# Weight hi/lo split buffers moved from a rotating tile pool to one hand-indexed SBUF tile, with a column offset for the Strassen-style pair parts

A Trainium2 kernel in Tile, reviewed for correctness before it was run.

## The reference

~~~python
import jax, jax.numpy as jnp
from jax import lax
import numpy as np
D_MODEL = 1024
BATCH = 1
SEQ = 512
DEPTH = 2
MEM_LEN = 256
GRID_W = 64
Q_BLOCK = 128
EPS = 1e-6
ATTN_HEADS = 8
ATTN_KV_HEADS = 2
HEAD_DIM = 64
ATTN_Q_W = ATTN_HEADS * HEAD_DIM
ATTN_KV_W = ATTN_KV_HEADS * HEAD_DIM
ROPE_THETA = 10000.0
GMLP_W = 512
GMLP_GROUPS = 4
GMLP_GROUP_W = GMLP_W // GMLP_GROUPS
GMLP_CHUNK = 128
LRU_W = 512
LRU_HEADS = 8
LRU_HEAD_W = LRU_W // LRU_HEADS
CONV_W = 4
LRU_C = 8.0
N_DIR = 2
N_BRANCH = 3
XATTN_HEADS = 4
XATTN_HEAD_DIM = D_MODEL // XATTN_HEADS
D_FF = 2816
MIX_IN_W = ATTN_Q_W + 2 * ATTN_KV_W + 2 * GMLP_W + 2 * LRU_W + N_BRANCH * D_MODEL
MIX_IN_SPLITS = (
    ATTN_Q_W,
    ATTN_Q_W + ATTN_KV_W,
    ATTN_Q_W + 2 * ATTN_KV_W,
    ATTN_Q_W + 2 * ATTN_KV_W + GMLP_W,
    ATTN_Q_W + 2 * ATTN_KV_W + 2 * GMLP_W,
    ATTN_Q_W + 2 * ATTN_KV_W + 2 * GMLP_W + LRU_W,
    ATTN_Q_W + 2 * ATTN_KV_W + 2 * GMLP_W + 2 * LRU_W,
)
kernel_name = "hybrid_gated_parallel_encoder"
def rms_norm(x, g):
    xf = x.astype(jnp.float32)
    y = xf * lax.rsqrt(jnp.mean(xf * xf, axis=-1, keepdims=True) + EPS)
    return (y * g.astype(jnp.float32)).astype(x.dtype)
def swiglu(h, w_in, w_out):
    a, b = jnp.split(h @ w_in, 2, axis=-1)
    return (jax.nn.silu(a) * b) @ w_out
def axial_rope_tables(seq_len):
    rows = seq_len // GRID_W
    row = jnp.repeat(jnp.arange(rows), GRID_W).astype(jnp.float32)
    col = jnp.tile(jnp.arange(GRID_W), rows).astype(jnp.float32)
    n_freq = HEAD_DIM // 4
    inv_freq = ROPE_THETA ** (-jnp.arange(n_freq, dtype=jnp.float32) / n_freq)
    ang_r = row[:, None] * inv_freq[None, :]
    ang_c = col[:, None] * inv_freq[None, :]
    return (jnp.cos(ang_r), jnp.sin(ang_r), jnp.cos(ang_c), jnp.sin(ang_c))
def _rotate(x, cos, sin):
    x1, x2 = jnp.split(x, 2, axis=-1)
    c = cos[:, None, :]
    s = sin[:, None, :]
    return jnp.concatenate([x1 * c - x2 * s, x2 * c + x1 * s], axis=-1)
def apply_axial_rope(x, tabs):
    cos_r, sin_r, cos_c, sin_c = tabs
    xf = x.astype(jnp.float32)
    x_row, x_col = jnp.split(xf, 2, axis=-1)
    out = jnp.concatenate([_rotate(x_row, cos_r, sin_r), _rotate(x_col, cos_c, sin_c)], axis=-1)
    return out.astype(x.dtype)
def gqa_block_attention(q, k, v):
    b, s, _, _ = q.shape
    nb = s // Q_BLOCK
    grp = ATTN_HEADS // ATTN_KV_HEADS
    qb = q.reshape(b, nb, Q_BLOCK, ATTN_KV_HEADS, grp, HEAD_DIM).transpose(1, 0, 2, 3, 4, 5)
    scale = HEAD_DIM ** -0.5
    def one_block(qi):
        sc = jnp.einsum('bqkgd,bskd->bkgqs', qi, k).astype(jnp.float32) * scale
        p = jax.nn.softmax(sc, axis=-1).astype(v.dtype)
        return jnp.einsum('bkgqs,bskd->bqkgd', p, v)
    o = lax.map(one_block, qb)
    return o.transpose(1, 0, 2, 3, 4, 5).reshape(b, s, ATTN_Q_W)
def gmlp_branch(u, v, v_norm, ws, bs):
    b, s, _ = u.shape
    nc = s // GMLP_CHUNK
    u = jax.nn.gelu(u)
    v = rms_norm(jax.nn.gelu(v), v_norm)
    vc = v.reshape(b, nc, GMLP_CHUNK, GMLP_GROUPS, GMLP_GROUP_W)
    sv = jnp.einsum('gpq,bcqgd->bcpgd', ws, vc) + bs.T[:, :, None]
    return u * sv.reshape(b, s, GMLP_W)
def depthwise_conv_centred(x, w, bias):
    out = lax.conv_general_dilated(
        x, w[:, None, :], window_strides=(1,),
        padding=[(CONV_W // 2, CONV_W - 1 - CONV_W // 2)],
        dimension_numbers=('NWC', 'WIO', 'NWC'),
        feature_group_count=x.shape[-1])
    return out + bias
def block_diag(x, w, bias):
    b, s, _ = x.shape
    y = jnp.einsum('bshi,hio->bsho', x.reshape(b, s, LRU_HEADS, LRU_HEAD_W), w)
    return y.reshape(b, s, LRU_W) + bias
def rg_lru(x, wa, ba, wi, bi, lam, reverse):
    r = jax.nn.sigmoid(block_diag(x, wa, ba).astype(jnp.float32))
    i = jax.nn.sigmoid(block_diag(x, wi, bi).astype(jnp.float32))
    log_a = -LRU_C * r * jax.nn.softplus(-lam.astype(jnp.float32))
    a = jnp.exp(log_a)
    bx = jnp.sqrt(-jnp.expm1(2.0 * log_a)) * (i * x.astype(jnp.float32))
    def combine(e1, e2):
        a1, b1 = e1
        a2, b2 = e2
        return a1 * a2, a2 * b1 + b2
    _, h = lax.associative_scan(combine, (a, bx), axis=1, reverse=reverse)
    return h.astype(x.dtype)
def lru_branch(xl, yl, conv_w, conv_b, wa, ba, wi, bi, lam):
    xc = depthwise_conv_centred(xl, conv_w, conv_b)
    h = (rg_lru(xc, wa[0], ba[0], wi[0], bi[0], lam[0], False)
         + rg_lru(xc, wa[1], ba[1], wi[1], bi[1], lam[1], True))
    return h * jax.nn.gelu(yl)
def cross_attention(h, mem_n, wq, wkv, wo):
    b, s, _ = h.shape
    m = mem_n.shape[1]
    q = (h @ wq).reshape(b, s, XATTN_HEADS, XATTN_HEAD_DIM)
    k, v = jnp.split(mem_n @ wkv, 2, axis=-1)
    k = k.reshape(b, m, XATTN_HEADS, XATTN_HEAD_DIM)
    v = v.reshape(b, m, XATTN_HEADS, XATTN_HEAD_DIM)
    sc = jnp.einsum('bqhd,bmhd->bhqm', q, k).astype(jnp.float32) * (XATTN_HEAD_DIM ** -0.5)
    p = jax.nn.softmax(sc, axis=-1).astype(v.dtype)
    o = jnp.einsum('bhqm,bmhd->bqhd', p, v).reshape(b, s, D_MODEL)
    return o @ wo
def setup_inputs(seed: int = 0) -> dict:
    key = jax.random.key(seed)
    ks = iter(jax.random.split(key, 40))
    L = DEPTH
    def nrm(shape, scale):
        return jax.random.normal(next(ks), shape, jnp.float32) * scale
    def gain(shape):
        return 1.0 + nrm(shape, 0.01)
    x = nrm((BATCH, SEQ, D_MODEL), 1.0)
    mem = nrm((BATCH, MEM_LEN, D_MODEL), 1.0)
    ffn1_norm = gain((L, D_MODEL))
    ffn1_w_in = nrm((L, D_MODEL, 2 * D_FF), D_MODEL ** -0.5)
    ffn1_w_out = nrm((L, D_FF, D_MODEL), D_FF ** -0.5)
    mix_norm = gain((L, D_MODEL))
    w_mix_in = nrm((L, D_MODEL, MIX_IN_W), D_MODEL ** -0.5)
    b_gate = nrm((L, N_BRANCH * D_MODEL), 0.01)
    q_norm = gain((L, HEAD_DIM))
    k_norm = gain((L, HEAD_DIM))
    attn_up = nrm((L, ATTN_Q_W, D_MODEL), ATTN_Q_W ** -0.5)
    gmlp_v_norm = gain((L, GMLP_W))
    gmlp_ws = nrm((L, GMLP_GROUPS, GMLP_CHUNK, GMLP_CHUNK), 0.5 * GMLP_CHUNK ** -0.5)
    gmlp_bs = gain((L, GMLP_GROUPS, GMLP_CHUNK))
    gmlp_up = nrm((L, GMLP_W, D_MODEL), GMLP_W ** -0.5)
    lru_conv_w = nrm((L, CONV_W, LRU_W), CONV_W ** -0.5)
    lru_conv_b = nrm((L, LRU_W), 0.01)
    lru_wa = nrm((L, N_DIR, LRU_HEADS, LRU_HEAD_W, LRU_HEAD_W), LRU_HEAD_W ** -0.5)
    lru_ba = nrm((L, N_DIR, LRU_W), 0.01)
    lru_wi = nrm((L, N_DIR, LRU_HEADS, LRU_HEAD_W, LRU_HEAD_W), LRU_HEAD_W ** -0.5)
    lru_bi = nrm((L, N_DIR, LRU_W), 0.01)
    a_pow_c = jax.random.uniform(next(ks), (L, N_DIR, LRU_W), jnp.float32, 0.9, 0.999)
    a0 = a_pow_c ** (1.0 / LRU_C)
    lru_lambda = jnp.log(a0) - jnp.log1p(-a0)
    lru_up = nrm((L, LRU_W, D_MODEL), LRU_W ** -0.5)
    w_mix_out = nrm((L, D_MODEL, D_MODEL), D_MODEL ** -0.5)
    xattn_norm = gain((L, D_MODEL))
    mem_norm = gain((L, D_MODEL))
    xattn_wq = nrm((L, D_MODEL, D_MODEL), D_MODEL ** -0.5)
    xattn_wkv = nrm((L, D_MODEL, 2 * D_MODEL), D_MODEL ** -0.5)
    xattn_wo = nrm((L, D_MODEL, D_MODEL), D_MODEL ** -0.5)
    ffn2_norm = gain((L, D_MODEL))
    ffn2_w_in = nrm((L, D_MODEL, 2 * D_FF), D_MODEL ** -0.5)
    ffn2_w_out = nrm((L, D_FF, D_MODEL), D_FF ** -0.5)
    final_norm = gain((D_MODEL,))
    return {
        "x": x, "mem": mem,
        "ffn1_norm": ffn1_norm, "ffn1_w_in": ffn1_w_in, "ffn1_w_out": ffn1_w_out,
        "mix_norm": mix_norm, "w_mix_in": w_mix_in, "b_gate": b_gate,
        "q_norm": q_norm, "k_norm": k_norm, "attn_up": attn_up,
        "gmlp_v_norm": gmlp_v_norm, "gmlp_ws": gmlp_ws, "gmlp_bs": gmlp_bs, "gmlp_up": gmlp_up,
        "lru_conv_w": lru_conv_w, "lru_conv_b": lru_conv_b,
        "lru_wa": lru_wa, "lru_ba": lru_ba, "lru_wi": lru_wi, "lru_bi": lru_bi,
        "lru_lambda": lru_lambda, "lru_up": lru_up,
        "w_mix_out": w_mix_out,
        "xattn_norm": xattn_norm, "mem_norm": mem_norm,
        "xattn_wq": xattn_wq, "xattn_wkv": xattn_wkv, "xattn_wo": xattn_wo,
        "ffn2_norm": ffn2_norm, "ffn2_w_in": ffn2_w_in, "ffn2_w_out": ffn2_w_out,
        "final_norm": final_norm,
    }
def reference(x, mem, ffn1_norm, ffn1_w_in, ffn1_w_out, mix_norm, w_mix_in, b_gate,
              q_norm, k_norm, attn_up, gmlp_v_norm, gmlp_ws, gmlp_bs, gmlp_up,
              lru_conv_w, lru_conv_b, lru_wa, lru_ba, lru_wi, lru_bi, lru_lambda, lru_up,
              w_mix_out, xattn_norm, mem_norm, xattn_wq, xattn_wkv, xattn_wo,
              ffn2_norm, ffn2_w_in, ffn2_w_out, final_norm):
    b, s, _ = x.shape
    tabs = axial_rope_tables(s)
    for l in range(DEPTH):
        x = x + 0.5 * swiglu(rms_norm(x, ffn1_norm[l]), ffn1_w_in[l], ffn1_w_out[l])
        h = rms_norm(x, mix_norm[l])
        q, k, v, gu, gv, lx, ly, g = jnp.split(h @ w_mix_in[l], MIX_IN_SPLITS, axis=-1)
        q = apply_axial_rope(rms_norm(q.reshape(b, s, ATTN_HEADS, HEAD_DIM), q_norm[l]), tabs)
        k = apply_axial_rope(rms_norm(k.reshape(b, s, ATTN_KV_HEADS, HEAD_DIM), k_norm[l]), tabs)
        v = v.reshape(b, s, ATTN_KV_HEADS, HEAD_DIM)
        y_attn = gqa_block_attention(q, k, v) @ attn_up[l]
        y_gmlp = gmlp_branch(gu, gv, gmlp_v_norm[l], gmlp_ws[l], gmlp_bs[l]) @ gmlp_up[l]
        y_lru = lru_branch(lx, ly, lru_conv_w[l], lru_conv_b[l], lru_wa[l], lru_ba[l],
                           lru_wi[l], lru_bi[l], lru_lambda[l]) @ lru_up[l]
        gates = jax.nn.sigmoid((g + b_gate[l]).astype(jnp.float32)).astype(x.dtype)
        gates = gates.reshape(b, s, N_BRANCH, D_MODEL)
        merged = gates[:, :, 0] * y_attn + gates[:, :, 1] * y_gmlp + gates[:, :, 2] * y_lru
        x = x + merged @ w_mix_out[l]
        x = x + cross_attention(rms_norm(x, xattn_norm[l]), rms_norm(mem, mem_norm[l]),
                                xattn_wq[l], xattn_wkv[l], xattn_wo[l])
        x = x + 0.5 * swiglu(rms_norm(x, ffn2_norm[l]), ffn2_w_in[l], ffn2_w_out[l])
    return rms_norm(x, final_norm)
_first_inputs = setup_inputs
def setup_inputs(seed=0):
    import zlib
    import numpy as np
    out = dict(_first_inputs(seed))
    spreads = {}
    factors = {'ffn1_norm': 8.0,
     'mix_norm': 5.717,
     'b_gate': 8.0,
     'q_norm': 8.0,
     'k_norm': 8.0,
     'gmlp_v_norm': 8.0,
     'gmlp_bs': 8.0,
     'lru_ba': 8.0,
     'lru_bi': 8.0,
     'xattn_norm': 8.0,
     'mem_norm': 8.0,
     'ffn2_norm': 8.0,
     'final_norm': 5.482}
    for name, (base, spread) in spreads.items():
        noise = np.random.default_rng([zlib.crc32(name.encode()), seed]).standard_normal(out[name].shape)
        drawn = base * np.exp(spread * noise) if base else spread * noise
        out[name] = __import__('jax').numpy.asarray(drawn.astype(out[name].dtype))
    for name, factor in factors.items():
        out[name] = (out[name] * factor).astype(out[name].dtype)
    return out
_narrow_inputs = setup_inputs
def setup_inputs(seed=0):
    out = dict(_narrow_inputs(seed))
    wider = {'gmlp_v_norm': 4.54,
     'lru_conv_b': 3.01,
     'lru_ba': 3.3,
     'lru_bi': 3.01,
     'ffn2_norm': 4.04,
     'final_norm': 6.16}
    for name, times in wider.items():
        mean = out[name].mean()
        out[name] = (mean + times * (out[name] - mean)).astype(out[name].dtype)
    return out
_drawn_inputs = setup_inputs
def setup_inputs(seed=0):
    import zlib
    import numpy as np
    out = dict(_drawn_inputs(seed))
    spreads = {}
    factors = {}
    for name, (base, spread) in spreads.items():
        noise = np.random.default_rng([zlib.crc32(name.encode()), seed]).standard_normal(out[name].shape)
        drawn = base * np.exp(spread * noise) if base else spread * noise
        out[name] = __import__('jax').numpy.asarray(drawn.astype(out[name].dtype))
    for name, factor in factors.items():
        out[name] = (out[name] * factor).astype(out[name].dtype)
    return out
~~~

## The kernel before

This version passed the check below.

Parts that the change does not touch are left out, as marked.

~~~python
import numpy as np
import concourse.bass as bass
import concourse.tile as tile
from concourse import mybir
F32 = mybir.dt.float32
F32R = mybir.dt.float32r
I32 = mybir.dt.int32
AF = mybir.ActivationFunctionType
ALU = mybir.AluOpType
AX = mybir.AxisListType
PSUM = bass.MemoryType.PSUM
P = 128
D = 1024
KD = D // P
S = 512
NTT = S // P
L = 2
MEM = 256
NMT = MEM // P
EPS = 1e-6
D_FF = 2816
NJ = D_FF // P
FB = ((4, 0), (0, 3), (0, 3), (0, 3))
HD = 64
GRID_W = 64
MAGIC = float(0x5F3759DF)
Q0, K0, GU0, GV0, LX0, LY0, G0 = 0, 512, 768, 1280, 1792, 2304, 2816
NSTAGE = 2
NW = 4
LOOK = 3
HALF = 1024
NSLOT = 14
SPARE = 2
LAG_T = 2
LAG_V = 1
PC = {}
_c = 0
for _n, _w in (("ffn1", 8), ("mix", 8), ("xattn", 8), ("mem", 8), ("ffn2", 8), ("bg", 24),
               ("cw", 16), ("cb", 4), ("ba", 8), ("bi", 8), ("lam", 8), ("bs", 4), ("fin", 8)):
    PC[_n] = _c
    _c += _w
NPC = _c
ROW = 4 * HD + 512
NCONST = 128 + 2 * NTT * HD
PAD = 336
LAGS = ((2, 2), (1, 2))
def branch_order():
    o = []
    for br, lag in LAGS:
        for m in range(KD):
            o.append(("gate", br, m))
            if m % 2 == 1 and m >= lag:
                o.append(("up", br, (m - lag) // 2))
        o += [("up", br, c) for c in range((KD - lag) // 2, KD // 2)]
    o += [("gate", 0, m) for m in range(KD)]
    return o + [("up", 0, c) for c in range(KD // 2)]
BRANCH_ORDER = branch_order()
def plan():
    out = []
    def add(key, parts, make):
        out.append((key, parts, make))
    def block(name, l, k0, nk, cols, n):
        def make(w):
            a = w[name][l][k0 * P:(k0 + nk) * P].reshape(nk, P, -1)
            a = np.stack([a[:, :, c:c + n] for c in cols], axis=2)
            return a.transpose(1, 0, 2, 3).reshape(P, -1)
        return make
    def blocks(name, l, parts):
        u = [block(name, l, k0, 4, (c,), P) for k0, c in parts]
        return lambda w: np.concatenate([f(w) for f in u], axis=1)
    def ffn(l, w_in, w_out):
        j = 0
        for b, (nc, npair) in enumerate(FB):
            j0 = j
            for _ in range(nc):
                first = l == 0 and j == 0 and w_in == "ffn1_w_in"
                add((w_in, l, j), [256, 256, 512, 1024] if first else [1024, 1024], block(w_in, l, 0, KD, (j * P, D_FF + j * P), P))
                j += 1
            for i in range(npair):
                a, g = (j * P, j * P + P), (D_FF + j * P, D_FF + j * P + P)
                side = (npair - i) % 2
                add((w_in, l, "P", j, side), [2048], blocks(w_in, l, [(0, c) for c in a] + [(4, c) for c in a]))
                add((w_in, l, "Q", j, side), [2048], blocks(w_in, l, [(4, c) for c in g] + [(0, c) for c in g]))
                j += 2
            for m in range(KD):
                add((w_out, l, b, m), [(j - j0) * P], block(w_out, l, j0, j - j0, (m * P,), P))
    def pairs(name, l, c0, n, tag):
        for c in range(n):
            add((tag, l, c), [1024, 1024],
                block(name, l, 0, KD, (c0 + 2 * c * P, c0 + (2 * c + 1) * P), P))
    def wide(name, l, c0, tag):
        for h in range(2):
            add((tag, l, h), [1024, 1024], block(name, l, 4 * h, 4, (c0,), 512))
    def quarter(name, l, k0, m0):
        u = [block(name, l, k0, 4, ((m0 + 2 * i) * P, (m0 + 2 * i + 1) * P), P) for i in range(2)]
        return lambda w: np.concatenate([u[0](w), u[1](w)], axis=1)
    def up2(name, l, c):
        u = [block(name, l, 0, 4, ((2 * c + i) * P,), P) for i in range(2)]
        return lambda w: np.concatenate([u[0](w), u[1](w)], axis=1)
    for l in range(L):
        ffn(l, "ffn1_w_in", "ffn1_w_out")
        pairs("w_mix_in", l, LX0, 2, "lx")
        add(("kv", l), [1024, 1024], block("w_mix_in", l, 0, KD, (K0,), 256))
        wide("w_mix_in", l, Q0, "q")
        pairs("w_mix_in", l, LY0, 2, "ly")
        wide("w_mix_in", l, GV0, "gv")
        wide("w_mix_in", l, GU0, "gu")
        for kind, br, i in BRANCH_ORDER:
            if kind == "gate":
                add(("gate", l, br, i), [1024], block("w_mix_in", l, 0, KD, (G0 + br * D + i * P,), P))
            else:
                add(("up", l, br, i), [1024], up2(("attn_up", "gmlp_up", "lru_up")[br], l, i))
        for g in range(2):
            for h in range(2):
                add(("mo", l, g, h), [1024, 1024], quarter("w_mix_out", l, 4 * h, 4 * g))
        pairs("xattn_wkv", l, 0, 4, "xk")
        pairs("xattn_wq", l, 0, 2, "xq")
        wide("xattn_wkv", l, D, "xv0")
        pairs("xattn_wq", l, 512, 2, "xq")
        wide("xattn_wkv", l, D + 512, "xv1")
        for g in range(2):
            for c in range(2):
                cols = (4 * g * P + 2 * c * P, 4 * g * P + (2 * c + 1) * P)
                add(("wo", l, g, c), [768, 768], block("xattn_wo", l, 0, 6, cols, P))
            add(("wo2", l, g), [1024], block("xattn_wo", l, 6, 2, tuple((4 * g + i) * P for i in range(4)), P))
        ffn(l, "ffn2_w_in", "ffn2_w_out")
    return out
def pack(w):
    f = {n: np.asarray(a) for n, a in w.items()}
    wts = np.concatenate([np.ascontiguousarray(mk(f)).reshape(-1) for _, _, mk in plan()])
    par = np.zeros((P, L, NPC), np.float32)
    rows = np.zeros((L, ROW), np.float32)
    def col(v):
        return v.reshape(-1, P).T
    for l in range(L):
        for nm, src in (("ffn1", "ffn1_norm"), ("mix", "mix_norm"), ("xattn", "xattn_norm"),
                        ("mem", "mem_norm"), ("ffn2", "ffn2_norm"), ("bg", "b_gate"), ("cb", "lru_conv_b")):
            c = col(f[src][l])
            par[:, l, PC[nm]:PC[nm] + c.shape[1]] = c
        for t in range(4):
            par[:, l, PC["cw"] + 4 * t:PC["cw"] + 4 * t + 4] = col(f["lru_conv_w"][l, t])
        for d in range(2):
            for nm, src in (("ba", "lru_ba"), ("bi", "lru_bi"), ("lam", "lru_lambda")):
                par[:, l, PC[nm] + 4 * d:PC[nm] + 4 * d + 4] = col(f[src][l, d])
        par[:, l, PC["bs"]:PC["bs"] + 4] = f["gmlp_bs"][l].T
        par[:, l, PC["fin"]:PC["fin"] + 8] = col(f["final_norm"])
        def swap(g):
            return g.reshape(2, 2, 16)[:, ::-1].reshape(-1)
        rows[l] = np.concatenate([f["q_norm"][l], swap(f["q_norm"][l]), f["k_norm"][l],
                                  swap(f["k_norm"][l]), f["gmlp_v_norm"][l]])
    bd = np.zeros((L, P, 4, 4, P), np.float32)
    for l in range(L):
        for c in range(4):
            for q, (nm, d) in enumerate((("lru_wa", 0), ("lru_wi", 0), ("lru_wa", 1), ("lru_wi", 1))):
                for e in range(2):
                    bd[l, e * 64:(e + 1) * 64, c, q, e * 64:(e + 1) * 64] = f[nm][l, d, 2 * c + e]
    bd = bd.reshape(L, P, -1)
    ws_t = f["gmlp_ws"].transpose(0, 3, 1, 2).reshape(L, P, 4 * P)
    xt = f["x"][0].T.reshape(KD, P, S).transpose(1, 0, 2)
    memt = f["mem"][0].T.reshape(KD, P, MEM).transpose(1, 0, 2)
    pos = np.arange(S)
    inv = (np.float32(10000.0) ** (-np.arange(16, dtype=np.float32) / np.float32(16))).astype(np.float32)
    ar = (pos // GRID_W).astype(np.float32)[:, None] * inv[None]
    ac = (pos % GRID_W).astype(np.float32)[:, None] * inv[None]
    cos = np.concatenate([np.cos(ar), np.cos(ar), np.cos(ac), np.cos(ac)], axis=1)
    sin = np.concatenate([-np.sin(ar), np.sin(ar), -np.sin(ac), np.sin(ac)], axis=1)
    const = np.concatenate(
        [np.eye(P, dtype=np.float32)]
        + [t.astype(np.float32).reshape(NTT, P, HD).transpose(1, 0, 2).reshape(P, -1) for t in (cos, sin)], axis=1)
    return {n: np.ascontiguousarray(a, dtype=np.float32)
            for n, a in dict(wts=wts, par=par, rows=rows, ws_t=ws_t, bd=bd, xt=xt, memt=memt, const=const).items()}
class Region:
    def __init__(self, arena, slot, q0, n):
        self.arena, self.slot, self.q0, self.n = arena, slot, q0, n
        t, dt = arena.tiles[slot]
        ap = t[:, q0 * 512:(q0 + n) * 512]
        self.r, self.f = (ap, None) if dt == F32R else (None, ap)
    def quarters(self):
        return [Region(self.arena, self.slot, self.q0 + i, 1) for i in range(self.n)]
    def free(self):
        self.arena.release(self)
class Arena:
    def __init__(self, pool, n):
        self.pool = pool
        self.tiles = [(None, None)] * n
        self.used = [[False] * 4 for _ in range(n)]
        self.age = [[0] * 4 for _ in range(n)]
        self.clock = 0
    def find(self, n, dt, used, kinds):
        best = None
        for i, u in enumerate(used):
            same = kinds[i] == dt
            if not same and any(u):
                continue
            for q in range(0, 4, n):
                if any(u[q:q + n]):
                    continue
                old = max(self.age[i][q:q + n]) if same else max(self.age[i])
                key = (0 if any(u) else 1, old)
                if best is None or key < best[0]:
                    best = (key, i, q)
        return best
    def has(self, *wanted):
        used = [list(u) for u in self.used]
        kinds = [t[1] for t in self.tiles]
        for n, dt in wanted:
            b = self.find(n, dt, used, kinds)
            if b is None:
                return False
            used[b[1]][b[2]:b[2] + n] = [True] * n
            kinds[b[1]] = dt
        return True
    def get(self, n, dt=F32):
        b = self.find(n, dt, self.used, [t[1] for t in self.tiles])
        assert b is not None, "arena full"
        _, i, q = b
        if self.tiles[i][1] != dt:
            self.tiles[i] = (self.pool.tile([P, 2048], dt, tag=f"slot{i}", name=f"slot{i}"), dt)
        self.used[i][q:q + n] = [True] * n
        return Region(self, i, q, n)
    def release(self, r):
        self.clock += 1
        for q in range(r.q0, r.q0 + r.n):
            assert self.used[r.slot][q]
            self.used[r.slot][q] = False
            self.age[r.slot][q] = self.clock
def emit(tc, wts, par, rows, ws_t, bd, xt, memt, const, out):
    nc = tc.nc
    pe, act, dve, pool, sp = nc.tensor, nc.scalar, nc.vector, nc.gpsimd, nc.sync
    chunks = plan()
    from contextlib import ExitStack
    ctx = ExitStack()
    keep = ctx.enter_context(tc.tile_pool(name="keep", bufs=1))
    stage_p = ctx.enter_context(tc.tile_pool(name="stage", bufs=NSTAGE))
    w_p = ctx.enter_context(tc.tile_pool(name="w", bufs=NW))
    row_p = ctx.enter_context(tc.tile_pool(name="row", bufs=1))
    small = ctx.enter_context(tc.tile_pool(name="small", bufs=2))
    ps_p = ctx.enter_context(tc.tile_pool(name="ps", bufs=8, space=PSUM))
    cst = keep.tile([P, NCONST], F32, name="cst")
    ones = keep.tile([P, P], F32, name="ones")
    ones_r = keep.tile([P, P], F32R, name="ones_r")
    eps_t = keep.tile([P, 1], F32, name="eps_t")
    warm = keep.tile([P, 1], F32, name="warm")
    mem_row = keep.tile([P, MEM], F32, name="mem_row")
    prm = keep.tile([P, L, NPC], F32, name="par")
    pr = [prm[:, l] for l in range(L)]
    lam_c = [keep.tile([P, 8], F32, name=f"lam{l}") for l in range(L)]
    keep.tile([P, PAD], F32, name="pad")
    x = keep.tile([P, KD, S], F32, name="x")
    xh = keep.tile([P, KD, S], F32R, name="xh")
    xl = keep.tile([P, KD, S], F32R, name="xl")
    arena = Arena(keep, NSLOT)
    get = arena.get
    def getr(n):
        return arena.get(n, F32R)
    ident = cst[:, 0:P]
    cos_t = cst[:, P:P + NTT * HD].rearrange("p (t d) -> p t d", t=NTT)
    sin_t = cst[:, P + NTT * HD:P + 2 * NTT * HD].rearrange("p (t d) -> p t d", t=NTT)
    def bank():
        return ps_p.tile([P, 512], F32, tag="ps", name="ps")
    class Stream:
        PAIR = ("S1", "A11", "A12", "S2", "S3", "A22", "S4")
        def __init__(self):
            self.parts = []
            off = 0
            self.off = []
            for i, (key, cols, _) in enumerate(chunks):
                self.off.append(off)
                off += sum(cols) * P
                if key[2:3] == ("P",):
                    self.parts += [(i, nm, 1024) for nm in self.PAIR]
                elif key[2:3] != ("Q",):
                    c0 = 0
                    for n in cols:
                        self.parts.append((i, c0, n))
                        c0 += n
            self.loaded = {}
            self.n_load = 0
            self.ready = {}
            self.n_split = 0
            self.pos = 0
            self.slots = None
            self.xs = None
        def side(self, i):
            key = chunks[i][0]
            return key[2:3] in (("P",), ("Q",)) and key[4] == 1
        def room(self, i):
            n = sum(self.side(j) == self.side(i) for j in self.loaded)
            return n < (2 if self.side(i) and self.slots else 0 if self.side(i) else NSTAGE)
        def load(self, parts=None, between=None, eng=sp):
            i = self.n_load
            if i >= len(chunks):
                return
            n = sum(chunks[i][1])
            if self.side(i):
                t = self.slots[chunks[i][0][2] == "Q"].f
            else:
                t = stage_p.tile([P, 2048], F32, tag="stage", name="stage")
            src = wts[self.off[i]:self.off[i] + P * n].rearrange("(p c) -> p c", p=P)
            if parts is None:
                mark["load"] = eng.dma_start(out=t[:, 0:n], in_=src).ins
            else:
                for j, (c0, c1) in enumerate(parts):
                    (sp if j else act).dma_start(out=t[:, c0:c1], in_=src[:, c0:c1])
                    between(j)
            self.loaded[i] = t
            self.n_load += 1
            if chunks[i][0][2:3] == ("Q",):
                s = self.xs[self.side(i)].f
                eng.dma_start(out=s, in_=self.dram(i, 1))
                pool.dma_start(out=s, in_=self.dram(i, 0), accum_op=ALU.add)
                pool.dma_start(out=t[:, 1024:2048], in_=self.dram(i - 1, 0), accum_op=ALU.add)
        def dram(self, i, h):
            return wts[self.off[i]:self.off[i] + P * 2048].rearrange("(p c) -> p c", p=P)[:, h * 1024:h * 1024 + 1024]
        def source(self, i, nm):
            p, q = self.loaded[i], self.loaded[i + 1]
            if nm in ("S1", "S2", "S4"):
                return self.xs[self.side(i)].f
            return {"A11": p[:, 0:1024], "A12": p[:, 1024:2048], "A22": q[:, 0:1024], "S3": q[:, 1024:2048]}[nm]
        def split(self):
            i, c0, n = self.parts[self.n_split]
            pair = chunks[i][0][2:3] == ("P",)
            while i and self.n_load <= i + pair + 3 and self.n_load < len(chunks) and self.room(self.n_load):
                self.load()
            assert self.n_load > i + pair
            t = self.source(i, c0) if pair else self.loaded[i][:, c0:c0 + n]
            hi = w_p.tile([P, HALF], F32R, tag="hi", name="whi")
            lo = w_p.tile([P, HALF], F32R, tag="lo", name="wlo")
            mark["whi"] = act.copy(hi[:, 0:n], t).ins
            dve.tensor_tensor(lo[:, 0:n], t, hi[:, 0:n].bitcast(F32), op=ALU.subtract)
            self.ready[self.n_split] = (hi, lo, n)
            self.n_split += 1
            if pair and c0 == self.PAIR[-1]:
                del self.loaded[i], self.loaded[i + 1]
            elif pair and c0 in ("S1", "S2"):
                pool.dma_start(out=t, in_=self.dram(i, int(c0 == "S2")), accum_op=ALU.add)
            elif not pair and c0 + n == sum(chunks[i][1]):
                del self.loaded[i]
        def take(self, key, nm=None):
            i, c0, n = self.parts[self.pos]
            assert chunks[i][0][:len(key)] == key and nm in (None, c0), (chunks[i][0], key)
            while self.n_split < len(self.parts) and self.n_split <= self.pos + LOOK:
                self.split()
            hi, lo, n = self.ready.pop(self.pos)
            self.pos += 1
            return hi[:, 0:n], lo[:, 0:n]
    ws = Stream()
    def mm3(ps, ah, al, bh, bl, start, stop):
        pe.matmul(ps, lhsT=ah, rhs=bh, start=start, stop=False)
        pe.matmul(ps, lhsT=ah, rhs=bl, start=False, stop=False)
        pe.matmul(ps, lhsT=al, rhs=bh, start=False, stop=stop)
    tasks = []
    mark = {}
    def tick(n=1):
        for _ in range(n):
            for t in list(tasks):
                try:
                    next(t)
                except StopIteration:
                    tasks.remove(t)
    def drain():
        while tasks:
            tick()
    def rsqrt_small(v, n, tag):
        b = small.tile([P, n], I32, tag=tag + "b", name="rsb")
        y = small.tile([P, n], F32, tag=tag + "y", name="rsy")
        a = small.tile([P, n], F32, tag=tag + "a", name="rsa")
        dve.tensor_scalar(b, v.bitcast(I32), 1, None, op0=ALU.logical_shift_right)
        dve.tensor_scalar(y.bitcast(I32), b, -1.0, MAGIC, op0=ALU.mult, op1=ALU.add)
        for _ in range(3):
            dve.tensor_tensor(a, y, y, op=ALU.mult)
            dve.scalar_tensor_tensor(a, a, -0.5, v, op0=ALU.mult, op1=ALU.mult)
            dve.scalar_tensor_tensor(y, a, 1.5, y, op0=ALU.add, op1=ALU.mult)
        return y
    def row_scale(row, parts, last=None):
        n = row.shape[-1]
        ps = bank()[:, 0:n]
        for i, a in enumerate(parts):
            pe.matmul(ps, lhsT=ones_r, rhs=a, start=i == 0, stop=last is None and i == len(parts) - 1)
        if last is not None:
            pe.matmul(ps, lhsT=ones, rhs=last, start=False, stop=True)
        yr, ar = get(1), get(1)
        y, a = yr.f[:, 0:n], ar.f[:, 0:n]
        act.activation(y, ps, AF.Abs_reciprocal_sqrt, scale=1.0 / D, bias=eps_t)
        dve.scalar_tensor_tensor(a, y, -0.5 / D, y, op0=ALU.mult, op1=ALU.mult)
        dve.scalar_tensor_tensor(a, ps, EPS * D, a, op0=ALU.add, op1=ALU.mult)
        dve.scalar_tensor_tensor(row, a, 1.5, y, op0=ALU.add, op1=ALU.mult)
        yr.free()
        ar.free()
    class Norm:
        def __init__(self, gain, adder=pool):
            self.gain = gain
            self.adder = adder
        def tile(self, m):
            self.parts(m)
            self.square(m)
        def parts(self, m):
            g = self.gain[:, m:m + 1]
            mark["xh"] = act.activation(xh[:, m], x[:, m], AF.Identity, scale=g).ins
            dve.scalar_tensor_tensor(xl[:, m], x[:, m], g, xh[:, m].bitcast(F32), op0=ALU.mult, op1=ALU.subtract)
        def square(self, m):
            if m == 0:
                self.acc = row_p.tile([P, 512], F32, tag="nacc", name="nacc")
                act.activation(self.acc, x[:, m], AF.Square)
                return
            sq = get(1)
            act.activation(sq.f, x[:, m], AF.Square)
            self.adder.tensor_tensor(self.acc, self.acc, sq.f, op=ALU.add)
            sq.free()
        def sums(self):
            o = getr(2)
            split_to(o.r[:, 0:512], o.r[:, 512:1024], self.acc)
            return o
        def finish(self):
            row = row_p.tile([P, 512], F32, tag="srow", name="srow")
            o = self.sums()
            row_scale(row, [o.r[:, 0:512], o.r[:, 512:1024]])
            o.free()
            return row
    class FinalNorm(Norm):
        def tile(self, m):
            if m == 0:
                self.o = [get(4), get(4)]
                self.row = row_p.tile([P, 512], F32, tag="srow", name="srow")
            self.square(m)
            act.activation(self.of(m, m + 1, 0, S), x[:, m:m + 1], AF.Identity, scale=self.gain[:, m:m + 1])
            if m == KD - 2:
                self.sum = self.sums()
                act.activation(warm, self.acc[:, 0:1], AF.Abs_reciprocal_sqrt)
        def of(self, m0, m1, c0, c1):
            o = self.o[m0 // 4].f.rearrange("p (m t) -> p m t", m=4)
            return o[:, m0 % 4:(m1 - 1) % 4 + 1, c0:c1]
        def half(self, h):
            m, c0, c1 = KD - 1, h * 256, h * 256 + 256
            sq = get(1)
            act.activation(sq.f[:, 0:256], x[:, m, c0:c1], AF.Square)
            act.activation(self.of(m, m + 1, c0, c1), x[:, m:m + 1, c0:c1], AF.Identity,
                           scale=self.gain[:, m:m + 1])
            row_scale(self.row[:, c0:c1], [self.sum.r[:, c0:c1], self.sum.r[:, 512 + c0:512 + c1]], sq.f[:, 0:256])
            sq.free()
            r = self.row[:, c0:c1].unsqueeze(1).to_broadcast([P, 2, 256])
            for i in range(KD // 2):
                o = self.of(2 * i, 2 * i + 2, c0, c1)
                (pool if i == 1 else dve).tensor_tensor(o, o, r, op=ALU.mult)
            for i in (0, 2, 1, 3):
                sp.dma_start(out=out[:, 2 * i:2 * i + 2, c0:c1], in_=self.of(2 * i, 2 * i + 2, c0, c1))
    def cols_of(s_row):
        ps = bank()
        for t in range(NTT):
            pe.transpose(ps[:, t * P:(t + 1) * P], s_row[:, t * P:(t + 1) * P], ident)
        c = small.tile([P, NTT], F32, tag="scol", name="scol")
        dve.tensor_copy(c, ps.rearrange("p (t i) -> p t i", t=NTT)[:, :, 0])
        return c
    def split_to(hi, lo, src):
        act.copy(hi, src)
        return dve.tensor_tensor(lo, src, hi.bitcast(F32), op=ALU.subtract).ins
    def pair_unit(tag, l, c, bh, bl, n=512, mid=0, hook=None):
        ps = [bank(), bank()]
        k = 0
        while k < KD:
            if k == KD // 2:
                tick(mid)
                if hook is not None:
                    hook()
            hi, lo = ws.take((tag, l, c))
            hi = hi.rearrange("p (k t c) -> p k t c", t=2, c=P)
            lo = lo.rearrange("p (k t c) -> p k t c", t=2, c=P)
            for i in range(hi.shape[1]):
                for t in range(2):
                    mm3(ps[t][:, 0:n], hi[:, i, t], lo[:, i, t], bh[k], bl[k], k == 0, k == KD - 1)
                k += 1
        return ps
    def wide_unit(tag, l, ah, al, nt, mid=0):
        ps = [bank() for _ in range(nt)]
        for c in range(2):
            if c == 1:
                tick(mid)
            for h in range(2):
                hi, lo = ws.take((tag, l, c))
                hi = hi.rearrange("p (k c) -> p k c", k=2)
                lo = lo.rearrange("p (k c) -> p k c", k=2)
                for t in range(nt):
                    for k2 in range(2):
                        k = 4 * c + 2 * h + k2
                        mm3(ps[t], ah[k][:, t * P:(t + 1) * P], al[k][:, t * P:(t + 1) * P],
                            hi[:, k2], lo[:, k2], k == 0, k == KD - 1)
        return ps
    xhk = [xh[:, k] for k in range(KD)]
    xlk = [xl[:, k] for k in range(KD)]
    def ffn(l, w_in, w_out, norm, nxt):
        row, held, gs = [], [], []
        mv = {}
        def finish():
            row.append(norm.finish())
        def gated(psa, psb):
            t = get(1)
            g = getr(2)
            dve.tensor_tensor(t.f, psa, row[0], op=ALU.mult)
            mark["silu"] = act.activation(t.f, t.f, AF.Silu).ins
            pool.tensor_tensor(t.f, t.f, row[0], op=ALU.mult)
            dve.tensor_tensor(t.f, t.f, psb, op=ALU.mult)
            mark["lo"] = split_to(g.r[:, 0:512], g.r[:, 512:1024], t.f)
            t.free()
            gs.append((g.r[:, 0:512], g.r[:, 512:1024], g))
        xn = []
        def quarter_of(h, t):
            return xn[h].f.rearrange("p (k c) -> p k c", k=4)[:, :, t * 256:(t + 1) * 256]
        def combos():
            xn.extend([get(4), get(4)])
            for m in range(KD):
                dve.scalar_tensor_tensor(xn[m // 4].f[:, m % 4 * 512:(m % 4 + 1) * 512], x[:, m],
                                         norm.gain[:, m:m + 1], row[0], op0=ALU.mult, op1=ALU.mult)
                if m % 4 == 3:
                    yield
            b11, b12, b21, b22 = (quarter_of(h, t) for h in range(2) for t in range(2))
            f = {}
            for nm, a, b, op in (("S1", b11, b12, ALU.subtract), ("S2", b22, "S1", ALU.add),
                                 ("S3", b12, b22, ALU.subtract), ("A22", b21, "S2", ALU.subtract)):
                r = get(2)
                c = r.f.rearrange("p (k c) -> p k c", k=4)
                dve.tensor_tensor(c, a, f[b][1] if isinstance(b, str) else b, op=op)
                f[nm] = r, c
                o = getr(4)
                split_to(o.r[:, 0:1024], o.r[:, 1024:2048], r.f)
                mv[nm] = ([o.r[:, k * 256:(k + 1) * 256] for k in range(4)],
                          [o.r[:, 1024 + k * 256:1024 + (k + 1) * 256] for k in range(4)], o)
                yield
            for r, _ in f.values():
                r.free()
        def in_place():
            for nm, h, t in (("A11", 0, 0), ("A12", 1, 0), ("S4", 1, 1)):
# ... lines 532 to 534 left out
                yield
        def pair(j):
            def product(nm):
                ps = bank()
# ... lines 539 to 575 left out
            for i in range(2):
                gs.append((g.r[:, i * 512:(i + 1) * 512], g.r[:, 1024 + i * 512:1024 + (i + 1) * 512],
                           None if i else g))
        j = 0
        for b, (nc, npair) in enumerate(FB):
            for _ in range(nc):
                held.append(pair_unit(w_in, l, j, xhk, xlk, hook=finish if norm is first and j == 1 else None))
                j += 1
                if norm is first and j == 1:
# ... lines 585 to 597 left out
            for _ in range(npair):
                pair(j)
                j += 2
                tick()
# ... lines 602 to 621 left out
            for m in range(KD):
                if m < 2:
                    ps, w = begun[m]
                    products(ps, w, whole, range(nj - 2, nj))
                else:
                    w = ws.take((w_out, l, b, m))
                tail = last and m == KD - 1 and isinstance(nxt, FinalNorm)
                for h in range(2 if tail else 1):
                    cs = slice(h * 256, h * 256 + 256) if tail else whole
                    if m >= 2:
                        ps = bank()[:, 0:cs.stop - cs.start]
# ... lines 633 to 636 left out
                if last and not tail:
                    nxt.tile(m)
                tick(2 if norm is first else 1)
            if nc:
                drain()
# ... lines 642 to 647 left out
    def mixer(l, norm, nxt):
# ... lines 649 to 668 left out
        def lru():
# ... lines 670 to 691 left out
            for c in range(4):
# ... lines 693 to 725 left out
                for d, (r, xi) in enumerate(rx):
# ... lines 727 to 729 left out
                    if d == 0:
                        dve.tensor_tensor_scan(r.f, a.f, xi.f, 0.0, op0=ALU.mult, op1=ALU.add)
                    else:
                        dve.tensor_tensor_scan(r.f[:, ::-1], a.f[:, ::-1], xi.f[:, ::-1], 0.0,
                                               op0=ALU.mult, op1=ALU.add)
# ... lines 735 to 752 left out
        def gmlp():
            v, u, ssq = st["v"], st["u"], st["vssq"]
            w = small.tile([P, NTT], F32, tag="gvar", name="gvar")
# ... lines 756 to 800 left out
        def head_squares(raw, nh, name):
            n = nh * HD
            ssq = small.tile([P, nh, NTT], F32, tag=name + "q", name=name + "q")
# ... lines 804 to 810 left out
        def head_scale(ssq, nh, name):
            scb = st["scol"].unsqueeze(1).to_broadcast([P, nh, NTT])
            s2 = small.tile([P, NTT], F32, tag=name + "s2", name=name + "s2")
            dve.tensor_tensor(s2, st["scol"], st["scol"], op=ALU.mult)
            dve.tensor_tensor(ssq, ssq, s2.unsqueeze(1).to_broadcast([P, nh, NTT]), op=ALU.mult)
            v = small.tile([P, nh, NTT], F32, tag=name + "v", name=name + "v")
# ... lines 817 to 819 left out
            c = small.tile([P, nh, NTT], F32, tag=name + "c", name=name + "c")
            dve.tensor_tensor(c, y.rearrange("p (h t) -> p h t", h=nh), scb, op=ALU.mult)
            return c
        def attention():
# ... lines 824 to 881 left out
            cq8 = small.tile([P, 8, NTT], F32, tag="cq8", name="cq8")
# ... lines 883 to 887 left out
            def scores(h, b):
                e, pr_ = h % 2, h // 2
                kv = h // 4
                mx = small.tile([P, 2], F32, tag="mx", name="mx")
                nb = small.tile([P, 2], F32, tag="nb", name="nb")
                sm = small.tile([P, 2], F32, tag="sm", name="sm")
                rc = small.tile([P, 2], F32, tag="rc", name="rc")
# ... lines 895 to 972 left out
        for c in range(2):
            ps = pair_unit("lx", l, c, xhk, xlk)
            if c == 0:
                s_row = norm.finish()
            else:
                scol = st["scol"] = cols_of(s_row)
            for i in range(2):
# ... lines 980 to 1015 left out
        st["vssq"] = small.tile([P, NTT], F32, tag="vssq", name="vssq")
# ... lines 1017 to 1091 left out
        for g in range(2):
            ps = [bank() for _ in range(4)]
            for h in range(2):
                for c in range(2):
# ... lines 1096 to 1100 left out
                    if h == 1:
                        for t in range(2):
                            m = 4 * g + 2 * c + t
                            dve.tensor_tensor(x[:, m], ps[2 * c + t], x[:, m], op=ALU.add)
                            nxt.tile(m)
# ... lines 1106 to 1151 left out
    def xattn(l, norm, nxt):
# ... lines 1153 to 1165 left out
        cs = small.tile([P, NTT], F32, tag="xcs", name="xcs")
# ... lines 1167 to 1176 left out
        def scores(h, b):
# ... lines 1178 to 1185 left out
            mx = small.tile([P, 2], F32, tag="mx", name="mx")
            nb = small.tile([P, 2], F32, tag="nb", name="nb")
            sm = small.tile([P, 2], F32, tag="sm", name="sm")
            rc = small.tile([P, 2], F32, tag="rc", name="rc")
# ... lines 1190 to 1261 left out
        for g in range(2):
# ... lines 1263 to 1281 left out
            for t in range(4):
# ... lines 1283 to 1287 left out
                nxt.tile(m)
# ... lines 1289 to 1292 left out
    def lam_prep(l):
        lam = pr[l][:, PC["lam"]:PC["lam"] + 8]
        z = [small.tile([P, 8], F32, tag=f"lz{i}", name=f"lz{i}") for i in range(5)]
# ... lines 1296 to 1337 left out
    for m in range(KD):
        if m == 3:
            ws.split()
        if m < 3:
            nrm.square(m)
        else:
            with tc.issue_after(mark["whi"]):
                nrm.square(m)
    for l in range(L):
# ... lines 1347 to 1352 left out
        xattn(l, n3, n4)
        nrm = FinalNorm(gains(l, "fin")) if l == L - 1 else Norm(gains(l + 1, "ffn1"))
        ffn(l, "ffn2_w_in", "ffn2_w_out", n4, nrm)
    ctx.close()
_NAMES = ("wts", "par", "rows", "ws_t", "bd", "xt", "memt", "const")
def kernel(**inputs):
# ... lines 1359 to 1363 left out
    args = {n: nc.dram_tensor(f"in_{n}", arrays[n].shape, F32, kind="ExternalInput").ap() for n in _NAMES}
    out = nc.dram_tensor("out_0", (P, KD, S), F32, kind="ExternalOutput").ap()
# ... lines 1366 to 1371 left out
~~~

## The change

The rotating `hi` and `lo` weight tiles are replaced by a single resident tile, `w_all`, which holds four slots of 2 × 1024 columns addressed by `n_split % NW`. Each slot keeps its hi half and lo half next to each other. Parts that belong to a pair are placed `SHIFT` columns further on, and 128 spare columns at the end of the tile take the offset of the last slot. Loads, the split arithmetic and the order in which weights are taken stay as they were.

~~~diff
--- before.py
+++ after.py
@@ -28,8 +28,9 @@
 NSTAGE = 2
 NW = 4
 LOOK = 3
 HALF = 1024
+SHIFT = 112
 NSLOT = 14
 SPARE = 2
 LAG_T = 2
 LAG_V = 1
@@ -231,9 +232,9 @@
     from contextlib import ExitStack
     ctx = ExitStack()
     keep = ctx.enter_context(tc.tile_pool(name="keep", bufs=1))
     stage_p = ctx.enter_context(tc.tile_pool(name="stage", bufs=NSTAGE))
-    w_p = ctx.enter_context(tc.tile_pool(name="w", bufs=NW))
+    w_p = ctx.enter_context(tc.tile_pool(name="w", bufs=1))
     row_p = ctx.enter_context(tc.tile_pool(name="row", bufs=1))
     small = ctx.enter_context(tc.tile_pool(name="small", bufs=2))
     ps_p = ctx.enter_context(tc.tile_pool(name="ps", bufs=8, space=PSUM))
     cst = keep.tile([P, NCONST], F32, name="cst")
@@ -252,8 +253,9 @@
     arena = Arena(keep, NSLOT)
     get = arena.get
     def getr(n):
         return arena.get(n, F32R)
+    w_all = w_p.tile([P, NW * 2 * HALF + 128], F32R, name="whl")
     ident = cst[:, 0:P]
     cos_t = cst[:, P:P + NTT * HD].rearrange("p (t d) -> p t d", t=NTT)
     sin_t = cst[:, P + NTT * HD:P + 2 * NTT * HD].rearrange("p (t d) -> p t d", t=NTT)
     def bank():
@@ -323,10 +325,10 @@
             while i and self.n_load <= i + pair + 3 and self.n_load < len(chunks) and self.room(self.n_load):
                 self.load()
             assert self.n_load > i + pair
             t = self.source(i, c0) if pair else self.loaded[i][:, c0:c0 + n]
-            hi = w_p.tile([P, HALF], F32R, tag="hi", name="whi")
-            lo = w_p.tile([P, HALF], F32R, tag="lo", name="wlo")
+            c = self.n_split % NW * 2 * HALF + (SHIFT if pair else 0)
+            hi, lo = w_all[:, c:c + HALF], w_all[:, c + HALF:c + 2 * HALF]
             mark["whi"] = act.copy(hi[:, 0:n], t).ins
             dve.tensor_tensor(lo[:, 0:n], t, hi[:, 0:n].bitcast(F32), op=ALU.subtract)
             self.ready[self.n_split] = (hi, lo, n)
             self.n_split += 1
~~~

## The check

The check is the build for the chip, then a run in the instruction-level simulator with its race detector on. The run must end, and the outputs must be finite and agree with the reference within bounds. The ways it can end:

A. it passes
B. a data race: two accesses to the same memory (SBUF, PSUM or DRAM) that nothing orders, a PSUM bank conflict among them
C. a semaphore race: a wait that different increments can meet, or an increment or clear that is not ordered with a wait and can change what the wait sees
D. deadlock or hang: instructions wait on each other for ever, whether the build finds the cycle, the simulator stops, or the run times out
E. NaN or inf turns up in an output or on the way
F. wrong values: finite, but they differ from the reference by more than the check allows
G. a read of memory that was never written or still holds another tile's data, or an access out of bounds
H. the build refuses the kernel: no space, an operand or instruction that the hardware rules do not allow, or a check of the builder such as low-precision accumulation
I. the chip stops the program with an error

## The review, before the run

**Slot geometry.** `c = self.n_split % NW * 2 * HALF + (SHIFT if pair else 0)` gives slot s the columns [2048s, 2048s+2048) for an ordinary part and [2048s+112, 2048s+2160) for a pair part. Slot 3 shifted ends at 8304, inside the 8320 columns of `w_all`, so nothing is out of bounds. A shifted slot 0, 1 or 2 runs 112 columns into the next slot. This is harmless only if the neighbour is also shifted or is dead.

**Which parts are live together.** `take` splits while `self.n_split <= self.pos + LOOK` and only then pops `pos`. Parts pos to pos+3 are therefore all written before part pos is read, so all four slots are live and the neighbour is never dead.

**Entering a pair block.** In layer 0, ffn1, the four single chunks have 4+2+2+2 parts, indices 0–9. The first `w_out` block has parts 10–17, and three pairs of seven parts follow, 18–38.
- Part 18 (S1, slot 2, shifted) covers 4208–6255. It is split inside the take of part 15, an ordinary part in slot 3 starting at 6144.
- The last 112 columns of S1's `lo` land on columns 0–111 of part 15's `hi` before any matmul of part 15 is emitted.
- Part 20 (slot 0, up to 2159) does the same to part 17 in slot 1. Part 19, in slot 3, spills only into the tail.
- `w_out` chunks 5 and 7 thus lose nearly all of their first k-block for 112 output features, since `lo` values are tiny residues.

**Leaving a pair block.** Part 38 (S4, slot 2) has `lo` at 5232–6255. Part 39 (`w_out`, slot 3) writes `hi` from 6144 during the take of part 36, two takes before part 38 is read. The last 112 columns of S4's `lo` become full-size weights of another matrix, and the `al`·`bh` matmul adds them in.

**Held weights.** The pool also protected a tile until its last reader, even a reader emitted later in the code. One tile with modulo slots does not.
- `ps, w = begun[m]` with `range(nj - 2, nj)` shows that chunks 0 and 1 of `w_out` are taken early and finished later. The code that fills `begun` is left out.
- If both are taken before the loop, the take of chunk 1 splits a part with the same index mod 4 as chunk 0. The remaining chunk 0 products then read chunk 4's weights. This would be wrong even with `SHIFT = 0`.

**Ordering.** `w_all` is one tile, and Tile records every read and write on it. The ACT copy to `hi`, the DVE subtract to `lo` and the PE reads are ordered as the code emits them. The overlapping writes are thus ordered and yield deterministic wrong data, not a race. The semaphores are all Tile's.

**Deadlock.** The tile is allocated once and never rotates. Every new dependency points backwards in program order. Stage rotation and `room` are unchanged.

**Uninitialised or stale reads.** Each slice `[:, 0:n]` is written by its own split before it is read, and the clobbering bytes belong to the same tile. Neither NaN fill nor earlier-tile ownership is triggered.

**Dtypes and operands.** `hi` and `lo` remain F32R, written by ACT and DVE, and the bitcast is used as before. Offsets are whole 4-byte elements and partitions start at 0.

**Space.** The weights grow from 32768 to 33280 bytes per partition, 512 more. The budget looks tight: 14 arena slots alone take 114688. The 1344-byte `pad` suggests some slack, but the lines left out prevent an exact sum.

**Numerics.** The damage is finite: norms, Silu and max-subtracted softmax keep the values bounded. Losing one of 22 hidden blocks in 112 features is roughly a 20 % error in that FFN term. With `ffn1_norm` scaled by 8, that term dominates the residual, so no reasonable bound would absorb it.

The least trusted place is the `SHIFT if pair` offset at the borders between pair and ordinary parts, together with modulo reuse under `begun`.

A 3%, B 3%, C 1%, D 2%, E 2%, F 81%, G 2%, H 5%, I 1%.

Forecast: F.

## The result

The version gave wrong values.

~~~text
output 0 (1, 512, 1024): relative error 8.011e-01 (under 2e-2 is asked for); farthest at (0, 132, 125): -11.086488723754883 for 12.850089073181152
~~~

## Why

The fault lies in the addressing that replaces the two pool tiles:

`c = self.n_split % NW * 2 * HALF + (SHIFT if pair else 0)`

The slot stride is 2 × 1024 columns, exactly one `hi` plus one `lo`. A pair part has 1024 columns, so its `lo` ends 112 columns past its slot: inside the next slot or, for slot 3, in the spare columns. That is harmless when the next slot holds another shifted part. When it holds an ordinary part and both are live, the one written first is damaged. Neighbours are live because `take` splits while `self.n_split <= self.pos + LOOK`, so parts pos to pos+3 are all written before part pos is read.

**Entering pairs.** In layer 0's `ffn1` the first block has 4+2+2+2 parts (0–9). Its `w_out` parts are 10–17, each 512 columns, and three pairs give parts 18–38.
- Part 18 (S1) is in slot 2. Its `lo` covers columns 5232–6255, and slot 3 starts at 6144.
- Slot 3 holds part 15. The take of part 15 splits part 18 first and only then pops part 15.
- The matmuls of part 15 therefore find S1's residues in columns 0–111 of `hi`. These columns are the first hidden block for 112 of the 128 output features of `w_out` chunk 5.
- Part 20 (slot 0, ending at 2159) damages part 17 (slot 1, chunk 7) in the same way. Part 19, in slot 3, spills only into the 128 spare columns.

**Leaving pairs.** Part 38 (S4, slot 2) also ends at 6255. Part 39, an ordinary part in slot 3, is split in the take of part 36, two takes before S4 is read. The last 112 columns of S4's `lo` become full-size weights of another matrix, and the `al`·`bh` matmul adds them in.

Such borders recur in every FFN, with two FFNs in each of two layers. All accesses go through one tile and follow code order. The data is finite and deterministic, so the run ends and only the comparison fails, with a relative error of 8.011e-01.

**A second weakness.** Each old tile kept its slot until all its readers had finished, including readers emitted later in the code. Modulo slots in one tile do not. `ps, w = begun[m]` shows that chunks 0 and 1 are begun earlier and finished in the loop. If both are taken before the loop, the take of part 11 splits part 14 into slot 2, where part 10 lies. The remaining products of chunk 0 would then read chunk 4. The filling of `begun` is left out above, so this is likely but not proved.

**Repair.** None is shown. The smallest one that the evidence supports is to undo the change in `split`: allocate `hi` and `lo` from `w_p` again with `bufs=NW`, and drop `w_all` and `SHIFT`. That is the text before the change, which passed.

Setting `SHIFT` to 0 (not run), or widening the slot stride to at least 2160 columns (not run), removes the border overlap. Neither answers the `begun` question, and the space for wider slots is not shown. The extra 128 columns of `w_all` only keep slot 3 in bounds. `bufs=1` is merely the count for a single tile.

**Not settled.** The message does not say what part of the error comes from the borders and what part from `begun`. The farthest point, feature 125, lies in `w_out` chunk 0 but outside its first 112 columns. Errors spread through all later stages, so this singles out neither cause.

## On a chip

Wrong values from the same overwrites would be expected on a chip: the splits write the same SBUF columns in program order before the matmuls read them, and nothing in that depends on timing or on a checker. This rests on the code; no chip run is shown.

## The review in hindsight

The review was right, and the slot arithmetic decided it. It set "A shifted slot 0, 1 or 2 runs 112 columns into the next slot" against the lookahead in `take`, concluded that "the neighbour is never dead", and then counted real part numbers on both sides of a pair block. It also separated an ordered overwrite from a race, which kept it off B, and noted that the overwriting bytes belong to the same tile, which kept it off G.

Its conditional point about `begun` was stated with the proper limit, since the code that fills it is left out. The estimate of "roughly a 20 % error" covers a single damaged hidden block in 112 features. It is not a forecast for the whole output, where the measured error is 0.80 after many such borders and later stages.

## What to carry to other kernels

When rotating pool tiles become hand-indexed slices of one tile, compare the largest end of each slot, every offset included, with the start of the next, and list which parts are live at that moment under the lookahead. Check the borders between kinds of parts with counted indices, because slots that all carry the same offset hide the overlap. Check also for a slice that is held past later takes: tracking in program order makes the overwrite orderly, not correct, so no race or stale-read check need fire, and the comparison with the reference may be the one check that shows it.
